# A change to a kernel

A Trainium2 kernel in raw Bass. Each change is traced through the code before it is run; then its result is given, and at the end why.

## The inputs

From the reference program:

~~~python
D_MODEL = 1024
BATCH = 1
SEQ = 1024
DEPTH = 2
POOL_WINDOWS = (2, 4, 8, 16)
N_POOL_GROUPS = 4
POOL_GROUP = D_MODEL // N_POOL_GROUPS
HEAD_DIM = 64
N_HEADS = D_MODEL // HEAD_DIM
N_KV_HEADS = 4
GROUP_SIZE = N_HEADS // N_KV_HEADS
N_BRANCH = 3
CMP_LEN = 32
CMP_STRIDE = 16
CMP_HIDDEN = 4 * HEAD_DIM
SLC_LEN = 64
N_SEL = 4
WINDOW = 256
Q_BLOCK = 128
FORCED_SCORE = 1.0e4
N_BUCKETS = 32
MAX_DISTANCE = 128
D_FF = (7 * D_MODEL) // 2
N_EXPERTS = 8
TOP_K = 2
EPS = 1e-6
NEG = -1e30
TINY = 1e-30
kernel_name = "yoco_pool_nsa_moe_hybrid"
_drawn_inputs = setup_inputs
def setup_inputs(seed: int = 0) -> dict:
    key = jax.random.key(seed)
    ks = iter(jax.random.split(key, 32))
    f32 = jnp.float32
    def nrm(shape, fan_in):
        return jax.random.normal(next(ks), shape, f32) * (fan_in ** -0.5)
    def gain(shape):
        return 1.0 + 0.05 * jax.random.normal(next(ks), shape, f32)
    n_a = DEPTH // 2
    n_b = DEPTH - n_a
    n_dense = (DEPTH + 1) // 2
    n_moe = DEPTH // 2
    HD = N_HEADS * HEAD_DIM
    return {
        "x": jax.random.normal(next(ks), (BATCH, SEQ, D_MODEL), f32),
        "rel_bias": 0.5 * jax.random.normal(next(ks), (N_BUCKETS, N_HEADS), f32),
        "norm_mix": gain((DEPTH, D_MODEL)),
        "norm_ffn": gain((DEPTH, D_MODEL)),
        "pool_w": nrm((n_a, N_POOL_GROUPS, POOL_GROUP, POOL_GROUP), POOL_GROUP),
        "pool_scale": gain((n_a, D_MODEL)),
        "norm_kv": gain((D_MODEL,)),
        "w_kv": nrm((D_MODEL, 2 * N_BRANCH * N_KV_HEADS * HEAD_DIM), D_MODEL),
        "g_k": gain((N_BRANCH, HEAD_DIM)),
        "cmp_pos": 0.1 * jax.random.normal(next(ks), (2, CMP_LEN, HEAD_DIM), f32),
        "cmp_w1": nrm((2, CMP_LEN * HEAD_DIM, CMP_HIDDEN), CMP_LEN * HEAD_DIM),
        "cmp_w2": nrm((2, CMP_HIDDEN, HEAD_DIM), CMP_HIDDEN),
        "w_qg": nrm((n_b, D_MODEL, HD + N_BRANCH * N_HEADS), D_MODEL),
        "g_q": gain((n_b, HEAD_DIM)),
        "w_o": nrm((n_b, HD, D_MODEL), HD),
        "ffn_wg": nrm((n_dense, D_MODEL, D_FF), D_MODEL),
        "ffn_wu": nrm((n_dense, D_MODEL, D_FF), D_MODEL),
        "ffn_wd": nrm((n_dense, D_FF, D_MODEL), D_FF),
        "router": nrm((n_moe, D_MODEL, N_EXPERTS), D_MODEL),
        "moe_wg": nrm((n_moe, N_EXPERTS, D_MODEL, D_FF), D_MODEL),
        "moe_wu": nrm((n_moe, N_EXPERTS, D_MODEL, D_FF), D_MODEL),
        "moe_wd": nrm((n_moe, N_EXPERTS, D_FF, D_MODEL), D_FF),
    }
def setup_inputs(seed=0):
    import zlib
    import numpy as np
    out = dict(_drawn_inputs(seed))
    spreads = {}
    factors = {'norm_kv': 2.702, 'g_k': 4.384, 'g_q': 4.023}
    for name, (base, spread) in spreads.items():
        noise = np.random.default_rng([zlib.crc32(name.encode()), seed]).standard_normal(out[name].shape)
        drawn = base * np.exp(spread * noise) if base else spread * noise
        out[name] = __import__('jax').numpy.asarray(drawn.astype(out[name].dtype))
    for name, factor in factors.items():
        out[name] = (out[name] * factor).astype(out[name].dtype)
    return out
~~~

## The kernel

This version passes the check below. Parts that the changes do not touch are left out, as marked.

~~~python
import concourse.bass as bass
from concourse import mybir
from contextlib import ExitStack, contextmanager
F32, F32R, I32, U32 = mybir.dt.float32, mybir.dt.float32r, mybir.dt.int32, mybir.dt.uint32
ALU, ACT, AX = mybir.AluOpType, mybir.ActivationFunctionType, mybir.AxisListType
SEQ, TILES, EPS = 1024, 8, 1e-6
N_GRP, GRP = 4, 256
N_EXP = 8
N_HEADS, N_KV, DH = 16, 4, 64
N_BUCKETS = 32
NEG, LOWEST = -1e30, -3.0e38
NEAR, CB = 384, 120
# ... lines 13 to 29 left out
P = 128
D = 1024
KT = D // P
# ... lines 33 to 39 left out
def swiglu_jobs(nc, name, wgu, wd, jobs, n_jobs, gather, y_rows, ident, widths):
    CAP = -(-max(widths) // P)
    with ExitStack() as ctx:
        new_semaphore = ctx.enter_context(phase_semaphores(nc))
        def sb(n, shape, dt=F32):
            return ctx.enter_context(nc.sbuf_tensor(f"{name}_{n}", shape, dt))
        def sem(n):
            return new_semaphore(f"{name}_{n}")
# ... lines 48 to 74 left out
        s_tr, s_tr_hi, s_tr_lo = sem("tr_done"), sem("tr_hi_done"), sem("tr_lo_done")
# ... lines 76 to 305 left out
        def _(pe):
# ... lines 307 to 317 left out
            def one_job(j, W):
                def job(W):
# ... lines 320 to 356 left out
                    def down(q, b):
# ... lines 358 to 360 left out
                        for u in range(2 * tiles):
# ... lines 362 to 364 left out
                            for a in range(GROUP):
                                rows = slice(t * P, (t + 1) * P)
# ... lines 367 to 394 left out
class Chain:
    def __init__(self, eng, sem, base):
        self.eng, self.sem, self.base, self.n = eng, sem, base, 0
    def step(self, instruction):
        self.n += 1
        instruction.then_inc(self.sem, 1)
        self.eng.wait_ge(self.sem, self.base + self.n)
# ... lines 402 to 416 left out
def pool_mixer(nc, x, gain_mix, gain_ffn, pool_scale, pool_w, bands, x_mid, h_ffn, identity, ident, ffn_jobs, dense_jobs, zeros,
               k_gains, k_gain_dram, rel_bias, onehot, vec_dram):
    NB1, NK = N_BUCKETS + 1, (2 * N_KV + 1) * DH
    with ExitStack() as ctx:
        new_semaphore = ctx.enter_context(phase_semaphores(nc))
        def sb(n, shape, dt=F32):
            return ctx.enter_context(nc.sbuf_tensor(f"pool_{n}", shape, dt))
        def sem(n):
            return new_semaphore(f"pool_{n}")
# ... lines 426 to 451 left out
        def rows(dram, i):
# ... lines 453 to 608 left out
def add_norm(nc, name, a, b, gain, x_out, h_out, ident, xt_hi=None, xt_lo=None, router=None, logits=None):
    with ExitStack() as ctx:
        new_semaphore = ctx.enter_context(phase_semaphores(nc))
        def sb(n, shape, dt=F32):
            return ctx.enter_context(nc.sbuf_tensor(f"{name}_{n}", shape, dt))
        def sem(n):
            return new_semaphore(f"{name}_{n}")
        at = [sb(f"a{s}", [P, D]) for s in range(2)]
# ... lines 617 to 622 left out
        t_ps = [ctx.enter_context(nc.psum_tensor(f"{name}_t{s}", [P, KT, P], F32)) for s in range(2)]
# ... lines 624 to 637 left out
        def rows(dram, i):
# ... lines 639 to 699 left out
        def _(dve):
# ... lines 701 to 724 left out
            def finish(i, s):
                if router is None:
                    dve.wait_ge(s_hi, i + 1)
                    dve.tensor_tensor(xt_lo[:, :, bass.ds(i * P, P)], t_ps[s][:, :, :], xt_hi[:, :, bass.ds(i * P, P)],
                                      ALU.subtract).then_inc(s_lo, 1)
                else:
                    dve.wait_ge(s_l, i + 1)
                    dve.tensor_copy(logits[:, bass.ds(i, 1), :], l_ps[s][:, :].rearrange("p (a e) -> p a e", a=1)).then_inc(s_lo, 1)
# ... lines 733 to 755 left out
def project(nc, name, xt_hi, xt_lo, w, w_gain, n_chunks, out, last_cols=512, side_loads=None):
    C = 512
    with ExitStack() as ctx:
        new_semaphore = ctx.enter_context(phase_semaphores(nc))
        def sb(n, shape, dt=F32):
            return ctx.enter_context(nc.sbuf_tensor(f"{name}_{n}", shape, dt))
        def sem(n):
            return new_semaphore(f"{name}_{n}")
# ... lines 764 to 768 left out
        ot = [sb(f"o{s}", [P, C]) for s in range(4)]
# ... lines 770 to 772 left out
        s_gain, s_scaled, s_hi, s_lo, s_first_half, s_ready, s_copied, s_side = (
# ... lines 774 to 801 left out
        def _(act):
            if w_gain is not None:
                act.wait_ge(s_gain, 16)
            with act.Fori(0, n_chunks) as c:
                for half in range(2):
# ... lines 807 to 811 left out
                    if w_gain is not None:
                        for k in range(HK):
                            kk = half * HK + k
                            act.activation(raw[half][:, k, :], raw[half][:, k, :], ACT.Copy,
                                           scale=gains[:, bass.ds(c, 1), kk:kk + 1].rearrange("p a b -> p (a b)")
# ... lines 817 to 820 left out
        def _(dve):
            dve.sem_inc(s_lo, 2)
            dve.sem_inc(s_copied, TILES)
            def copy_out(c, i, cols=C):
                dve.wait_ge(s_ready, c * TILES + (i + 2))
                if begun(c, 1) or i >= 4:
                    dve.wait_ge(s_out[i % 4], c * 32 + 16 * (i // 4))
                dve.tensor_copy(ot[i % 4][:, 0:cols], ps[i][:, 0:cols]).then_inc(s_copied, 1)
# ... lines 829 to 846 left out
        def _(pe):
            pe.sem_inc(s_first_half, 1)
            pe.sem_inc(s_ready, 1)
            def chunk(c, cols):
                for half in range(2):
                    pe.wait_ge(s_lo, c * 2 + half + 3)
                    for i in range(TILES):
                        if half == 0:
                            pe.wait_ge(s_copied, c * TILES + (i + 1))
                        for k in range(HK):
                            kk = half * HK + k
                            rows = slice(i * P, (i + 1) * P)
# ... lines 859 to 869 left out
def project_heads(nc, x_mid, y_ffn, w_kvq, w_gate, chunk_gains, k_gain, ident, x1, qkv, kt_dram, qt_dram, gates, raw, w_lo1,
                  side_loads, late_loads):
    C, NC = 512, 5
# ... lines 873 to 875 left out
    with ExitStack() as ctx:
        new_semaphore = ctx.enter_context(phase_semaphores(nc))
        def sb(n, shape, dt=F32):
            return ctx.enter_context(nc.sbuf_tensor(f"kvq_{n}", shape, dt))
        def sem(n):
            return new_semaphore(f"kvq_{n}")
# ... lines 882 to 885 left out
        at, bt = work[0:2], work[2:4]
        st, tout = work[0:2], work[2:4]
        ot_pair = sb("o", [P, 2, C])
        ot = [ot_pair[:, s, :] for s in range(2)]
# ... lines 890 to 898 left out
        t_ps = [ctx.enter_context(nc.psum_tensor(f"kvq_t{s}", [P, KT, P], F32)) for s in range(2)]
# ... lines 900 to 912 left out
        def rows(dram, i):
# ... lines 914 to 1088 left out
        def _(dve):
# ... lines 1090 to 1187 left out
            dve.tensor_scalar(gates[:, :, :], gates[:, :, :], 1.0, None, ALU.add).then_inc(s_gate_sum, 1)
            dve.wait_ge(s_gate_sum, 1)
            dve.reciprocal(gates[:, :, :], gates[:, :, :]).then_inc(s_gates, 1)
        @block.tensor
        def _(pe):
# ... lines 1193 to 1214 left out
            def transpose_heads(n):
# ... lines 1216 to 1219 left out
                for j in range(8):
                    part = k_view(m % 2)[:, j // 2, 2 * (j % 2):2 * (j % 2) + 2, :] if n < 3 * TILES else q_view(m % 2)[:, j, :, :]
# ... lines 1222 to 1250 left out
def compress_keys(nc, zrow, first_w1, pos, w1, w2, kc_gain, ident, kct, vc):
    NBL = 64
    with ExitStack() as ctx:
        new_semaphore = ctx.enter_context(phase_semaphores(nc))
        def sb(n, shape, dt=F32):
            return ctx.enter_context(nc.sbuf_tensor(f"cmp_{n}", shape, dt))
        def sem(n):
            return new_semaphore(f"cmp_{n}")
        MP = SEQ // 2
# ... lines 1260 to 1271 left out
        t_ps = [ctx.enter_context(nc.psum_tensor(f"cmp_t{s}", [P, MP], F32)) for s in range(4)]
        h_ps = [ctx.enter_context(nc.psum_tensor(f"cmp_h{s}", [P, N_KV, NBL], F32)) for s in range(2)]
        o_ps = [ctx.enter_context(nc.psum_tensor(f"cmp_o{s}", [NBL, N_KV, DH], F32)) for s in range(2)]
        s_const, s_half, s_zero = sem("const"), sem("half"), sem("zero")
        s_tr, s_zt, s_blk, s_h, s_hid, s_o, s_fin = (sem(n) for n in ("tr", "zt", "blk", "h", "hid", "o", "fin"))
        s_chain, s_pool, s_ss, s_rs, s_norm, s_st, s_ktr = (
            sem(n) for n in ("chain", "pool", "ss", "rs", "norm", "st", "ktr"))
# ... lines 1279 to 1281 left out
        def _(sp):
# ... lines 1283 to 1285 left out
            sp.dma_start(kg[:, :], kc_gain.to_broadcast([NBL, DH])).then_inc(s_const, 16)
        @block.gpsimd
        def _(pool):
# ... lines 1289 to 1293 left out
            row_rstd(pool, Chain(pool, s_pool, 0), ss[:, :], ss[:, :], DH, minus_half[:, :]).then_inc(s_rs, 1)
        @block.scalar
        def _(act):
            act.dma_start(w1s[1][:, :, :], w1[1].rearrange("(l p) n -> p l n", p=P)).then_inc(s_w1, 16)
            for z in range(2):
                for g in range(N_KV):
                    act.wait_ge(s_tr, z * N_KV + g + 1)
                    act.copy(zt[z][:, g, 0:MP], t_ps[g][:, :]).then_inc(s_zt, 1)
# ... lines 1302 to 1306 left out
            for a in range(2):
                act.copy(kst[:, :, a, :], kc[:, :, :]).then_inc(s_st, 1)
            act.wait_ge(s_ktr, 1)
            for g in range(N_KV):
                for copy in range(2):
                    act.copy(kct[:, g, copy * NBL:(copy + 1) * NBL], t_ps[g][:, 0:NBL]).then_inc(s_fin, 1)
            act.wait_ge(s_fin, 2 * N_KV)
        @block.vector
        def _(dve):
# ... lines 1316 to 1333 left out
            chain.step(dve.tensor_tensor(kc[:, :, :], kc[:, :, :],
                                         ss[:, :].rearrange("p (h a) -> p h a", a=1).to_broadcast([NBL, N_KV, DH]), ALU.mult))
            dve.tensor_tensor(kc[:, :, :], kc[:, :, :],
                              kg[:, :].rearrange("p (a d) -> p a d", a=1).to_broadcast([NBL, N_KV, DH]), ALU.mult).then_inc(s_norm, 1)
        @block.tensor
        def _(pe):
            for z in range(2):
                for g in range(N_KV):
                    if z == 1:
                        pe.wait_ge(s_zt, g + 1)
                    for m in range(MP // P):
                        last = pe.transpose(t_ps[g][:, m * P:(m + 1) * P], zrow[z][:, m, g, :, :].rearrange("p l d -> p (l d)"), ident)
                    last.then_inc(s_tr, 1)
# ... lines 1347 to 1362 left out
            for z in range(2):
                pe.wait_ge(s_hid, z * 2 + 2)
                for g in range(N_KV):
                    for n in range(2):
                        last = pe.matmul(o_ps[z][:, g, :], hidT[z][:, n, g, :], w2s[:, z, n, :], start=(n == 0), stop=(n == 1))
                last.then_inc(s_o, 1)
            pe.wait_ge(s_st, 2)
            for g in range(N_KV):
                last = pe.transpose(t_ps[g][:, 0:NBL], kst[:, g, :, :].rearrange("p a d -> p (a d)"), ident[0:NBL, 0:NBL])
            last.then_inc(s_ktr, 1)
def bias_tables(eng, part, parts, bias_vec, win, win_mask, cmpb, done):
    rows = range(P * part // parts, P * (part + 1) // parts)
    for q in rows:
        eng.dma_start(win[q:q + 1, :, P:3 * P], bias_vec[:, 127 - q:127 - q + 2 * P].rearrange("(a h) n -> a h n", a=1)
                      ).then_inc(done, 16)
    if part + 1 < parts:
        return len(rows)
    eng.dma_start(win[:, :, 0:P], win_mask.rearrange("p (a n) -> p a n", a=1).to_broadcast([P, N_HEADS, P])).then_inc(done, 16)
# ... lines 1381 to 1383 left out
    return len(rows) + 9
def attend(nc, qkv, kt_dram, qt_dram, kt, kct, vc, gates, win, cmpb, sel_const, row_valid, ident, ot_dram, side_store):
    with ExitStack() as ctx:
        new_semaphore = ctx.enter_context(phase_semaphores(nc))
        def sb(n, shape, dt=F32):
            return ctx.enter_context(nc.sbuf_tensor(f"att_{n}", shape, dt))
        def sem(n):
# ... lines 1391 to 1424 stand in the diff
            for b in range(8):
                order.append(("unit", u, b))
                if u % 4 == 1 and b % 2 and u // 4 + 1 < TILES:
                    order.append(("cmp", u // 4 + 1, b // 2))
        number = {step: n for n, step in enumerate(order)}
        def cmp_step(i, g):
            return number["cmp", i, g]
        def unit_step(u, b):
            return number["unit", u, b]
        def key_tiles(u):
            i = u // 4
            w0 = max(0, i - 2)
            return ([("cmp", 0, 0)] + [("win", (t - i + 2) * P, t) for t in range(w0, i + 1)]
                    + [("slc", t * P, t) for t in range(i + 1)])
        first_pt = [0]
        for u in range(4 * TILES):
            first_pt.append(first_pt[-1] + len(key_tiles(u)))
# ... lines 1442 to 1453 stand in the diff
            def load_q(i):
                sp.dma_start(qt[i % 2][:, :, :].bitcast(F32), qt_dram[i * P:(i + 1) * P, :].rearrange("p (h t) -> p h t", t=P)
# ... lines 1456 to 1463 stand in the diff
            for u in range(4 * TILES):
                i, g = divmod(u, 4)
# ... lines 1466 to 1486 stand in the diff
                pool.wait_ge(s_sel, i - 1)
                if n >= 2:
                    v, q = divmod(n - 2, R)
                    pool.wait_ge(s_sread, unit_step(v + 8, 2 * q) + 1)
                pool.tensor_tensor(near[n % 2][:, :].rearrange("p (b c) -> p b c", c=DH),
# ... lines 1492 to 1542 stand in the diff
            exp_cmp(0)
            for i in range(TILES):
                for g in range(N_KV):
                    u = 4 * i + g
                    if g == 2 and i + 1 < TILES:
                        exp_cmp(i + 1)
                    for b in range(8):
                        k = 8 * u + b
                        if b % 2 == 0:
                            p = p_slc[u % 2][:, b // 2, 0:(i + 1) * P]
# ... lines 1553 to 1592 stand in the diff
            def cmp_max(i):
                pc = p_cmp[i % 2]
                dve.wait_ge(s_sread, cmp_step(i, 3) + 1)
                chain.step(dve.tensor_reduce(c_min[:, :], pc[:, :, :], AX.X, ALU.min))
                dve.tensor_tensor(pc[:, :, :], pc[:, :, :], bc(c_min[:, :], NBL), ALU.subtract).then_inc(s_cready, 1)
            def cmp_scale(i):
                pc = p_cmp[i % 2]
                dve.wait_ge(s_cexp, i + 1)
                chain.step(dve.tensor_reduce(c_rs[:, :], pc[:, :, :], AX.X, ALU.add))
                chain.step(dve.reciprocal(c_rs[:, :], c_rs[:, :]))
                if i == 0:
# ... lines 1604 to 1613 stand in the diff
                chain.step(dve.scalar_tensor_tensor(out=imp[:, :, :], in0=fours[:, :, :, 3], scalar=0.5, in1=imp[:, :, :],
# ... lines 1615 to 1620 stand in the diff
                chain.step(dve.tensor_reduce(top[:, :], imp[:, :, :], AX.X, ALU.max))
                chain.step(dve.tensor_tensor(pick[:, :, :], imp[:, :, :], bc(top[:, :], NSB), ALU.is_equal))
                chain.step(dve.tensor_tensor(pick[:, :, :], pick[:, :, :], per_group(2 * TILES), ALU.mult))
                chain.step(dve.tensor_reduce(top[:, :], pick[:, :, :], AX.X, ALU.max))
                chain.step(dve.tensor_tensor(pick[:, :, :], pick[:, :, :], bc(top[:, :], NSB), ALU.is_equal))
                chain.step(dve.tensor_tensor(pick[:, :, :], pick[:, :, :], per_group(TILES + i), ALU.add))
                dve.tensor_scalar(sel[i % 2][:, :, :], pick[:, :, :], 1.0, NEG, ALU.subtract, ALU.mult).then_inc(s_sel, 1)
                dve.wait_ge(s_sel, i - 1)
            def add_bias(u, b):
                i, g = divmod(u, 4)
                r, k, n = b // 2, 8 * u + b, unit_step(u, b)
                c = k % 8
# ... lines 1633 to 1639 stand in the diff
                if b % 2 or i < 2:
                    if b % 2:
                        lo = max(0, 2 - i) * P
                        out, keys = p_win[u % 2][:, r, lo:3 * P], 3 * P - lo
                    else:
                        keys = (i + 1) * P
                        out = p_slc[u % 2][:, r, 0:keys]
                    dve.tensor_tensor_reduce(out, win[:, h, 3 * P - keys:3 * P], ps[:, 0:keys], 1.0, -LOWEST,
                                             ALU.add, ALU.min, neg_max[:, c:c + 1]).then_inc(s_sread, 1)
                else:
                    far = (i - 1) * P
                    out = p_slc[u % 2][:, r, :]
                    chain.step(dve.tensor_tensor_reduce(
                        out[:, 0:far].rearrange("p (b c) -> p b c", c=DH), bc(sel[i % 2][:, g, 0:2 * i - 2], DH),
                        ps[:, 0:far].rearrange("p (b c) -> p b c", c=DH), 1.0, -LOWEST, ALU.add, ALU.min, far_min[:, c:c + 1]))
                    m = (u - 8) * R + r
                    dve.wait_ge(s_near, m + 1)
                    dve.tensor_tensor_reduce(out[:, far:far + 2 * P], near[m % 2][:, :], ps[:, far:far + 2 * P], 1.0,
                                             far_min[:, c:c + 1], ALU.add, ALU.min, neg_max[:, c:c + 1]).then_inc(s_sread, 1)
            for g in range(N_KV):
                cmp_bias(0, g)
            cmp_max(0)
            cmp_scale(0)
            for i in range(TILES):
                for g in range(N_KV):
# ... lines 1665 to 1672 stand in the diff
                            if g == 1 and b == 7:
                                cmp_max(i + 1)
# ... lines 1675 to 1690 stand in the diff
                if n >= 2:
                    pe.wait_ge(s_sread, n - 1)
            def cmp_scores(i, g):
                n = cmp_step(i, g)
                free_scores(n)
                for r in range(R):
                    last = pe.matmul(s_ps[n % 2][:, r * P:(r + 1) * P], qt[i % 2][:, 4 * g + r, :].bitcast(F32), kct[:, g, :],
                                     start=True, stop=True)
                last.then_inc(s_scores, 1)
            def scores(u, b):
                i, g = divmod(u, 4)
                n = unit_step(u, b)
                free_scores(n)
                if g == 0 and b == 0:
                    pe.wait_ge(s_keys, i + 1)
                q = qt[i % 2][:, 4 * g + b // 2, :]
                t0 = max(0, i - 2) * P if b % 2 else 0
                for c0 in range(t0, (i + 1) * P, 512):
                    c1 = min(c0 + 512, (i + 1) * P)
                    for hl in range(2):
                        last = pe.matmul(s_ps[n % 2][:, c0 - t0:c1 - t0], q, kt[:, 4 * (b % 2) + g, hl, c0:c1],
# ... lines 1712 to 1755 stand in the diff
                    if y == 0:
                        pe.wait_ge(s_qt[x % 2], 16 * (x // 2 + 1))
                    cmp_scores(x, y)
                else:
                    scores(x, y)
                if waiting:
                    values_part(*waiting)
# ... lines 1763 to 1771 stand in the diff
        raw = [ctx.enter_context(nc.sbuf_tensor(f"split_raw{s}", [P, SEQ], F32)) for s in range(4)]
        s_in = [new_semaphore(f"split_in{s}") for s in range(4)]
        s_hi, s_lo = (new_semaphore(f"split_{n}") for n in ("hi", "lo"))
        block = ctx.enter_context(nc.Block())
        @block.sync
        def _(sp):
            for k in range(KT):
# ... lines 1779 to 1782 left out
        def _(act):
            for k in range(KT):
                act.wait_ge(s_in[k % 4], 16 * (k // 4 + 1))
                act.copy(xt_hi[:, k, :], raw[k % 4][:, :]).then_inc(s_hi, 1)
# ... lines 1787 to 1791 left out
def route(nc, logits, consts, before, token_ids, slots, weights, jobs, slot_tokens):
    E3 = LONGEST * N_EXP
    NR = MAX_JOBS + 1
    with ExitStack() as ctx:
        new_semaphore = ctx.enter_context(phase_semaphores(nc))
        def sb(n, shape, dt=F32):
            return ctx.enter_context(nc.sbuf_tensor(f"route_{n}", shape, dt))
        def sem(n):
            return new_semaphore(f"route_{n}")
        te = [P, TILES, N_EXP]
        con = sb("con", [P, ROUTE_CONSTS])
        lower, ones = sb("lower", [P, P]), sb("ones", [P, P])
# ... lines 1804 to 1819 left out
        at, pick = sb("at", [P, NR, E3]), sb("pick", [P, NR, E3])
        records = sb("records", [P, 64])
        c_ps = ctx.enter_context(nc.psum_tensor("route_c", te, F32))
        r_ps = ctx.enter_context(nc.psum_tensor("route_r", te, F32))
        s_in, s_one, s_both, s_mm, s_chain, s_low, s_exp, s_slots, s_zero, s_zeroed, s_scatter, s_jobs = (
            sem(n) for n in ("in", "one", "both", "mm", "chain", "low", "exp", "slots", "zero", "zeroed", "scatter", "jobs"))
# ... lines 1826 to 1837 left out
        def _(pool):
            pool.memset(zero[:, :], 0).then_inc(s_zero, 1)
            pool.memset(ones[:, :], 1.0).then_inc(s_one, 1)
# ... lines 1841 to 1849 left out
        def _(act):
            act.wait_ge(s_low, 1)
            act.activation(ratio[:, :], low[:, :], ACT.Exp).then_inc(s_exp, 1)
        @block.tensor
        def _(pe):
# ... lines 1855 to 1857 left out
            pe.matmul(c_ps[:, :, :], ones[:, :], both[:, :, :], start=True, stop=True).then_inc(s_mm, 1)
            pe.matmul(r_ps[:, :, :], lower[:, :], both[:, :, :], start=True, stop=True).then_inc(s_mm, 1)
        @block.vector
        def _(dve):
# ... lines 1862 to 1883 left out
            dve.wait_ge(s_exp, 1)
# ... lines 1885 to 1939 left out
def combine(nc, x, y, slots, weights, out):
    with ExitStack() as ctx:
        new_semaphore = ctx.enter_context(phase_semaphores(nc))
        S = 3
# ... lines 1944 to 1967 left out
        def _(dve):
            for i in range(TILES):
# ... lines 1970 to 1972 left out
                for choice, yt in enumerate((y1, y2)):
                    dve.scalar_tensor_tensor(out=xt[s][:, :], in0=yt[s][:, :], scalar=weights[:, choice, i:i + 1], in1=xt[s][:, :],
                                             op0=ALU.mult, op1=ALU.add).then_inc(s_sum, 1)
# ... lines 1976 to 1984 left out
def trunk(nc, x, onehot, rel_bias, gain_mix0, gain_ffn0, gain_ffn1, pool_w, pool_scale, chunk_gains, w_kvq, w_gate, k_gains,
          cmp_pos, cmp_w1, cmp_w2, w_o, ffn_wgu, ffn_wd, router, moe_wgu, moe_wd, bands, identity, win_mask,
          sel_const, row_valid, route_const, before, token_ids, ffn_jobs, out):
    def dram(name, shape, dt=F32):
        return nc.dram_tensor(name, shape, dt, kind="Internal").ap()
    x_mid, h_ffn, y_ffn, x1 = (dram(n, [SEQ, D]) for n in ("x_mid", "h_ffn", "y_ffn", "x1"))
    qkv = dram("qkv", [SEQ, 6 * 512])
# ... lines 1992 to 1998 left out
    with ExitStack() as whole:
        def sb(stack, name, shape, dt=F32):
            return stack.enter_context(nc.sbuf_tensor(name, shape, dt))
        ident_t = sb(whole, "ident", [P, P])
        ident = ident_t[:, :]
# ... lines 2004 to 2007 left out
        def zero_rows(sp, u):
            sp.dma_start(y_moe.rearrange("(p s) (a d) -> p s a d", p=P, a=4)[:, u, :, :],
                         zeros[:, :].rearrange("p (a d) -> p a d", a=1).to_broadcast([P, 4, D // 4])).then_inc(s_y_zeroed, 16)
# ... lines 2011 to 2017 left out
        with ExitStack() as att:
            win = sb(att, "win", [P, N_HEADS, 3 * P])
            cmpb = sb(att, "cmpb", [P, N_HEADS, CB])
            gates = sb(att, "gates", [P, TILES, 3 * N_HEADS])
            kct = sb(att, "kct", [P, N_KV, P])
            vc = sb(att, "vc", [P // 2, N_KV, DH])
            with ExitStack() as early:
# ... lines 2025 to 2028 left out
                def compress_inputs(sp, done):
                    for z in range(2):
                        rows = qkv[:, z * 256:(z + 1) * 256].rearrange("(m p l) (g d) -> p m g l d", p=P, l=2, d=DH)
# ... lines 2032 to 2042 left out
            kt = sb(att, "kt", [P, 2 * N_KV, 2, SEQ], F32R)
# ... lines 2044 to 2082 left out
def shape_constants():
# ... lines 2084 to 2087 left out
        last = N_BUCKETS - 1
# ... lines 2089 to 2104 left out
    sel = np.zeros((P, 2 * TILES + 1, nsb), f)
    blk = np.arange(nsb)[None, :]
    for i in range(TILES):
        own = 2 * i + np.arange(P)[:, None] // 64
# ... lines 2109 to 2131 left out
def kernel(x, rel_bias, norm_mix, norm_ffn, pool_w, pool_scale, norm_kv, w_kv, g_k, cmp_pos, cmp_w1, cmp_w2, w_qg, g_q,
# ... lines 2133 to 2163 left out
    for name in _INS:
        v = np.ascontiguousarray(arrays[name])
        ins[f"in_{name}"] = v
        args.append(nc.dram_tensor(f"in_{name}", v.shape, mybir.dt.from_np(v.dtype), kind="ExternalInput").ap())
# ... lines 2168 to 2171 left out
~~~

## The check

Each version is built for the chip and then run in the instruction-level simulator with its race detector on. The run must end, and the outputs must be finite and agree with the reference within bounds. A version can fail by a data race, a semaphore race, a deadlock, NaN or inf, wrong values, a read of memory that it has not written, or a refusal by the build. The simulator fills memory that was never written with NaN and refuses most reads of bytes that still belong to an earlier tile.

## Change 1, to the kernel above

~~~diff
--- before.py
+++ after.py
@@ -1391,34 +1391,35 @@
             return new_semaphore(f"att_{n}")
         R = N_HEADS // N_KV
         NBL, NSB = 64, 16
-        vs, vw = sb("vs", [P, TILES, N_KV * DH]), sb("vw", [P, TILES, N_KV * DH])
+        vs, vw = sb("vs", [P, TILES, N_KV, DH + 1]), sb("vw", [P, TILES, N_KV, DH + 1])
         qt = [sb(f"qt{s}", [P, N_HEADS, P], F32R) for s in range(2)]
         p_slc = [sb(f"p_slc{s}", [P, R, SEQ]) for s in range(2)]
         p_win = [sb(f"p_win{s}", [P, R, 3 * P]) for s in range(2)]
         p_cmp = [sb(f"p_cmp{s}", [P, N_HEADS, NBL]) for s in range(2)]
         shares = sb("shares", [P, N_HEADS, NBL])
         near = [sb(f"near{s}", [P, 2 * P]) for s in range(2)]
-        pt = [sb(f"pt{s}", [P, R, P]) for s in range(4)]
+        pt = [sb(f"pt{s}", [P, R, P]) for s in range(3)]
         ot = [sb(f"ot{s}", [P, 2, P]) for s in range(2)]
-        far_min, neg_max, sums, scale = sb("far_min", [P, 8]), sb("neg_max", [P, 8]), sb("sums", [P, 8]), sb("scale", [P, 8])
+        far_min, neg_max = sb("far_min", [P, 8]), sb("neg_max", [P, 8])
         c_min, c_rs = sb("c_min", [P, N_HEADS]), sb("c_rs", [P, N_HEADS])
-        c_scale = [sb(f"c_scale{s}", [P, N_HEADS]) for s in range(2)]
+        share_of = [sb(f"share_of{s}", [P, N_HEADS, 3]) for s in range(2)]
+        inverse = sb("inverse", [P, 2, 2, 2])
+        branches, o_sum = sb("branches", [P, R, 3, DH]), sb("o_sum", [P, R, DH])
         group_p = sb("group_p", [P, N_KV, NBL])
         imp, pick, top = sb("imp", [P, N_KV, NSB]), sb("pick", [P, N_KV, NSB]), sb("top", [P, N_KV])
         sel = [sb(f"sel{s}", [P, N_KV, NSB]) for s in range(2)]
         consts = sb("consts", [P, 2 * TILES + 1, NSB])
-        valid, minus_one = sb("valid", [P, 1]), sb("minus_one", [P, 1])
+        valid = sb("valid", [P, 1])
         s_ps = [ctx.enter_context(nc.psum_tensor(f"att_s{s}", [P, SEQ], F32)) for s in range(2)]
         t_ps = [ctx.enter_context(nc.psum_tensor(f"att_t{s}", [P, R, P], F32)) for s in range(2)]
-        o_ps = [ctx.enter_context(nc.psum_tensor(f"att_o{s}", [P, 512], F32)) for s in range(2)]
+        o_ps = ctx.enter_context(nc.psum_tensor("att_o", [P, 2, 512], F32))
+        o_parts = o_ps[:, :, 0:6 * (DH + 1)].rearrange("p k (r b c) -> p k r b c", b=3, c=DH + 1)
         s_const, s_qt = sem("const"), [sem(f"qt{s}") for s in range(2)]
-        s_kt, s_keys, s_values = sem("kt"), sem("keys"), sem("values")
-        s_scores, s_sread, s_exp, s_scale, s_slc_scaled, s_win_scaled = (
-            sem(n) for n in ("scores", "sread", "exp", "scale", "slc_scaled", "win_scaled"))
-        s_cready, s_cexp, s_cscale, s_cscaled, s_sel, s_near = (
-            sem(n) for n in ("cready", "cexp", "cscale", "cscaled", "sel", "near"))
-        s_tr, s_pt_act, s_pt_dve, s_pv, s_oevac = (sem(n) for n in ("tr", "pt_act", "pt_dve", "pv", "oevac"))
-        s_chain, s_inverse, s_ot_out = sem("chain"), sem("inverse"), [sem(f"ot_out{s}") for s in range(2)]
+        s_kt, s_keys, s_ones = sem("kt"), sem("keys"), sem("ones")
+        s_scores, s_sread, s_exp = (sem(n) for n in ("scores", "sread", "exp"))
+        s_cready, s_cexp, s_sel, s_near = (sem(n) for n in ("cready", "cexp", "sel", "near"))
+        s_tr, s_copied, s_pv, s_weighed, s_summed = (sem(n) for n in ("tr", "copied", "pv", "weighed", "summed"))
+        s_chain, s_adding, s_ot_out = sem("chain"), sem("adding"), [sem(f"ot_out{s}") for s in range(2)]
         block = ctx.enter_context(nc.Block())
         order = [("cmp", 0, g) for g in range(N_KV)]
         for u in range(4 * TILES):
@@ -1442,12 +1443,24 @@
         def part(u, b0):
             n, b = len(key_tiles(u)), max(b0, 2)
             return range(first_pt[u] + n * (b - 2) // 6, first_pt[u] + n * (b - 1) // 6) if b0 >= 2 else range(0)
+        UNITS = 4 * TILES
+        turns = []
+        for u in range(UNITS):
+            for b in range(8):
+                turns.extend(("p", m) for m in part(u, b))
+                if b == 5 and u:
+                    turns.append(("out", u - 1))
+        turns.append(("out", UNITS - 1))
+        turn_of = {turn: e for e, turn in enumerate(turns)}
         @block.sync
         def _(sp):
             def load_keys(i):
                 sp.dma_start(kt[:, :, :, i * P:(i + 1) * P].bitcast(F32), kt_dram[i * P:(i + 1) * P, :]
                              .rearrange("p (h l t) -> p h l t", l=2, t=P)).then_inc(s_kt, 16)
-                sp.wait_ge(s_kt, 16 * (i + 1))
+                for v, at in ((vs, 768), (vw, 1280)):
+                    sp.dma_start(v[:, i, :, 0:DH], qkv[i * P:(i + 1) * P, at:at + N_KV * DH].rearrange("p (g n) -> p g n", n=DH)
+                                 ).then_inc(s_kt, 16)
+                sp.wait_ge(s_kt, 48 * (i + 1))
                 sp.sem_inc(s_keys, 1)
             sp.dma_start(consts[:, :, :], sel_const).then_inc(s_const, 16)
             sp.dma_start(valid[:, :], row_valid).then_inc(s_const, 16)
@@ -1456,8 +1469,6 @@
                              ).then_inc(s_qt[i % 2], 16)
             load_q(0)
             load_keys(0)
-            sp.dma_start(vs[:, :, :], qkv[:, 768:1024].rearrange("(i p) n -> p i n", p=P)).then_inc(s_values, 16)
-            sp.dma_start(vw[:, :, :], qkv[:, 1280:1536].rearrange("(i p) n -> p i n", p=P)).then_inc(s_values, 16)
             load_q(1)
             for i in range(1, TILES):
                 load_keys(i)
@@ -1466,21 +1477,15 @@
                 if g == 2 and i + 2 < TILES:
                     sp.wait_ge(s_scores, unit_step(4 * i + 3, 7) + 1)
                     load_q(i + 2)
-                sp.wait_ge(s_oevac, u + 1)
+                sp.wait_ge(s_copied, turn_of["out", u] + 1)
                 sp.dma_start(ot_dram[:, 2 * g:2 * g + 2, i * P:(i + 1) * P], ot[u % 2][:, :, :]).then_inc(s_ot_out[u % 2], 16)
                 side_store(sp, u)
             for s in range(2):
                 sp.wait_ge(s_ot_out[s], 16 * 2 * TILES)
         @block.gpsimd
         def _(pool):
-            inverses = Chain(pool, s_inverse, 1)
-            pool.memset(minus_one[:, :], -1.0).then_inc(s_inverse, 1)
-            pool.wait_ge(s_inverse, 1)
-            def scale_cmp(i):
-                pool.wait_ge(s_cscale, i + 1)
-                pool.tensor_tensor(p_cmp[i % 2][:, :, :], p_cmp[i % 2][:, :, :],
-                                   c_scale[i % 2][:, :].rearrange("p (h a) -> p h a", a=1).to_broadcast([P, N_HEADS, NBL]),
-                                   ALU.mult).then_inc(s_cscaled, 1)
+            for v in (vs, vw):
+                pool.memset(v[:, :, :, DH:DH + 1], 1.0).then_inc(s_ones, 1)
             def near_bias(u, r):
                 i, g = divmod(u, 4)
                 n = (u - 8) * R + r
@@ -1492,51 +1497,41 @@
                                    win[:, 4 * g + r, P:3 * P].rearrange("p (b c) -> p b c", c=DH),
                                    sel[i % 2][:, g, 2 * i - 2:2 * i + 2].rearrange("p (b a) -> p b a", a=1).to_broadcast([P, 4, DH]),
                                    ALU.add).then_inc(s_near, 1)
-            def finish(k):
-                u, b = divmod(k, 8)
-                i, g = divmod(u, 4)
-                pool.wait_ge(s_exp, k + 1)
-                if k >= 8:
-                    pool.wait_ge(s_win_scaled if b % 2 else s_slc_scaled, (k - 8) // 2 + 1)
-                at, c = (4 * g + b // 2) * 3 + 1 + b % 2, slice(k % 8, k % 8 + 1)
-                inverses.step(pool.tensor_tensor(sums[:, c], sums[:, c], minus_one[:, :], ALU.pow))
-                pool.tensor_tensor(scale[:, c], gates[:, i, at:at + 1], sums[:, c], ALU.mult).then_inc(s_scale, 1)
-            scale_cmp(0)
-            for i in range(TILES):
-                for g in range(N_KV):
-                    u = 4 * i + g
-                    for b in range(8):
-                        if i >= 2 and b % 2 == 0:
-                            near_bias(u, b // 2)
-                        if b or u:
-                            finish(8 * u + b - 1)
-                        if g == 2 and b == 2 and i + 1 < TILES:
-                            scale_cmp(i + 1)
-            finish(8 * 4 * TILES - 1)
+            def add_branches(u):
+                pool.wait_ge(s_weighed, u + 1)
+                if u:
+                    pool.wait_ge(s_tr, turn_of["out", u - 1] + 1)
+                pool.tensor_tensor(o_sum[:, :, :], branches[:, :, 0, :], branches[:, :, 1, :], ALU.add).then_inc(s_adding, 1)
+                pool.wait_ge(s_adding, u + 1)
+                pool.tensor_tensor(o_sum[:, :, :], o_sum[:, :, :], branches[:, :, 2, :], ALU.add).then_inc(s_summed, 1)
+            for u in range(UNITS):
+                for r in range(R):
+                    if u >= 8:
+                        near_bias(u, r)
+                    if r == 1 and u >= 2:
+                        add_branches(u - 2)
+            add_branches(UNITS - 2)
+            add_branches(UNITS - 1)
         @block.scalar
         def _(act):
-            def copy_pt(m):
-                act.wait_ge(s_tr, m + 1)
-                if m >= 4:
-                    act.wait_ge(s_pv, m - 3)
+            def copy_turn(turn):
+                e = turn_of[turn]
+                act.wait_ge(s_tr, e + 1)
+                kind, m = turn
+                if kind == "out":
+                    if m >= 2:
+                        act.wait_ge(s_ot_out[m % 2], 16 * (m // 2))
+                    act.copy(ot[m % 2][:, :, :], t_ps[e % 2][:, 0:2, :]).then_inc(s_copied, 1)
+                    return
+                if m >= 3:
+                    act.wait_ge(s_pv, m - 2)
                 rows = NBL if m in first_pt else P
-                act.copy(pt[m % 4][0:rows, :, :], t_ps[m % 2][0:rows, :, :]).then_inc(s_pt_act, 1)
-            def scale_slc(k):
-                u, b = divmod(k, 8)
-                p = p_slc[u % 2][:, b // 2, 0:(u // 4 + 1) * P]
-                act.wait_ge(s_scale, k + 1)
-                act.mul(p, p, scale[:, k % 8:k % 8 + 1]).then_inc(s_slc_scaled, 1)
-            def copy_out(u):
-                act.wait_ge(s_pv, first_pt[u + 1])
-                if u >= 2:
-                    act.wait_ge(s_ot_out[u % 2], 16 * (u // 2))
-                act.copy(ot[u % 2][:, :, :], o_ps[u % 2][:, 0:2 * P].rearrange("p (a q) -> p a q", a=2)).then_inc(s_oevac, 1)
+                act.copy(pt[m % 3][0:rows, :, :], t_ps[e % 2][0:rows, :, :]).then_inc(s_copied, 1)
             def values_part(u, b):
                 for m in part(u, b):
-                    if m == first_pt[u] + 1 and u >= 1:
-                        copy_out(u - 1)
-                    if m % 2 == 0:
-                        copy_pt(m)
+                    copy_turn(("p", m))
+                if b == 5 and u:
+                    copy_turn(("out", u - 1))
             def exp_cmp(i):
                 act.wait_ge(s_cready, i + 1)
                 act.activation(p_cmp[i % 2][:, :, :], p_cmp[i % 2][:, :, :], ACT.Exp, scale=-1.0).then_inc(s_cexp, 1)
@@ -1553,40 +1548,37 @@
                         else:
                             p = p_win[u % 2][:, b // 2, max(0, 2 - i) * P:3 * P]
                         act.wait_ge(s_sread, unit_step(u, b) + 1)
-                        if k >= 8:
-                            act.wait_ge(s_scale, k - 7)
-                        act.activation(p, p, ACT.Exp, scale=-1.0, bias=neg_max[:, k % 8:k % 8 + 1],
-                                       accum_out=sums[:, k % 8:k % 8 + 1]).then_inc(s_exp, 1)
-                        if b % 2 and k >= 3:
-                            scale_slc(k - 3)
+                        act.activation(p, p, ACT.Exp, scale=-1.0, bias=neg_max[:, k % 8:k % 8 + 1]).then_inc(s_exp, 1)
                         if u:
                             values_part(u - 1, b)
-            scale_slc(8 * 4 * TILES - 2)
             for b in range(8):
-                values_part(4 * TILES - 1, b)
-            copy_out(4 * TILES - 1)
+                values_part(UNITS - 1, b)
+            copy_turn(("out", UNITS - 1))
         @block.vector
         def _(dve):
             dve.wait_ge(s_const, 32)
             chain = Chain(dve, s_chain, 0)
             def bc(ap, n):
                 return ap.rearrange("p (h a) -> p h a", a=1).to_broadcast([P, ap.shape[1], n])
-            def copy_pt(m):
-                dve.wait_ge(s_tr, m + 1)
-                if m >= 4:
-                    dve.wait_ge(s_pv, m - 3)
-                rows = NBL if m in first_pt else P
-                dve.tensor_copy(pt[m % 4][0:rows, :, :], t_ps[m % 2][0:rows, :, :]).then_inc(s_pt_dve, 1)
-            def scale_win(k):
-                u, b = divmod(k, 8)
-                p = p_win[u % 2][:, b // 2, max(0, 2 - u // 4) * P:3 * P]
-                dve.wait_ge(s_scale, k + 1)
-                dve.tensor_scalar(p, p, scale[:, k % 8:k % 8 + 1], None, ALU.mult).then_inc(s_win_scaled, 1)
+            def weigh(u):
+                i, g = divmod(u, 4)
+                own = slice(4 * g, 4 * g + 4)
+                shares_of = share_of[i % 2][:, own, :]
+                dve.wait_ge(s_pv, first_pt[u + 1])
+                chain.step(dve.reciprocal(inverse[:, :, :, :], o_parts[:, :, :, 1:3, DH]))
+                chain.step(dve.tensor_tensor(shares_of[:, :, 1:3], inverse[:, :, :, :].rearrange("p k r b -> p (k r) b"),
+                                             gates[:, i, 12 * g:12 * g + 12].rearrange("p (h b) -> p h b", b=3)[:, :, 1:3], ALU.mult))
+                if u:
+                    dve.wait_ge(s_summed, u)
+                dve.tensor_tensor(branches[:, :, :, :].rearrange("p (k r) b c -> p k (r b) c", k=2),
+                                  o_ps[:, :, 0:6 * (DH + 1)].rearrange("p k (n c) -> p k n c", c=DH + 1)[:, :, :, 0:DH],
+                                  shares_of.rearrange("p (k r) b -> p k (r b)", k=2).rearrange("p k (n a) -> p k n a", a=1)
+                                  .to_broadcast([P, 2, 6, DH]), ALU.mult).then_inc(s_weighed, 1)
             def cmp_bias(i, g):
                 n = cmp_step(i, g)
                 dve.wait_ge(s_scores, n + 1)
                 if i >= 2 and g == 0:
-                    dve.wait_ge(s_tr, first_pt[4 * (i - 1)])
+                    dve.wait_ge(s_tr, turn_of["p", first_pt[4 * (i - 1)] - 1] + 1)
                 hs = slice(4 * g, 4 * g + 4)
                 dve.tensor_tensor(p_cmp[i % 2][:, hs, :], s_ps[n % 2][:, 0:4 * P].rearrange("p (r c) -> p r c", c=P)[:, :, 0:NBL],
                                   cmpb[:, hs, 56 - 8 * i:56 - 8 * i + NBL], ALU.add).then_inc(s_sread, 1)
@@ -1604,10 +1596,9 @@
                     chain.step(dve.tensor_scalar(c_rs[:, :], c_rs[:, :], valid[:, 0:1], None, ALU.mult))
                 if i >= 2:
                     chain.step(dve.tensor_tensor(shares[:, :, :], pc[:, :, :], bc(c_rs[:, :], NBL), ALU.mult))
-                    dve.wait_ge(s_cscaled, i - 1)
-                dve.tensor_tensor(c_scale[i % 2][:, :], c_rs[:, :],
-                                  gates[:, i, :].rearrange("p (h b) -> p h b", b=3)[:, :, 0], ALU.mult).then_inc(s_cscale, 1)
-            def select_blocks(i):
+                chain.step(dve.tensor_tensor(share_of[i % 2][:, :, 0], c_rs[:, :],
+                                             gates[:, i, :].rearrange("p (h b) -> p h b", b=3)[:, :, 0], ALU.mult))
+            def block_scores(i):
                 chain.step(dve.tensor_reduce(group_p[:, :, :], shares[:, :, :].rearrange("p (g r) c -> p g c r", r=R), AX.X, ALU.add))
                 fours = group_p[:, :, :].rearrange("p g (j c) -> p g j c", c=4)
                 chain.step(dve.tensor_reduce(imp[:, :, :], fours[:, :, :, 0:3], AX.X, ALU.add))
@@ -1615,6 +1606,7 @@
                                                     op0=ALU.mult, op1=ALU.add))
                 chain.step(dve.scalar_tensor_tensor(out=imp[:, :, 1:NSB], in0=fours[:, :, 0:NSB - 1, 3], scalar=0.5,
                                                     in1=imp[:, :, 1:NSB], op0=ALU.mult, op1=ALU.add))
+            def select_blocks(i):
                 def per_group(row):
                     return consts[:, row:row + 1, :].to_broadcast([P, N_KV, NSB])
                 chain.step(dve.tensor_tensor(imp[:, :, :], imp[:, :, :], per_group(i), ALU.add))
@@ -1633,7 +1625,7 @@
                 ps = s_ps[n % 2]
                 dve.wait_ge(s_scores, n + 1)
                 if u >= 2 and b == 0:
-                    dve.wait_ge(s_tr, first_pt[u - 1])
+                    dve.wait_ge(s_tr, turn_of["p", first_pt[u - 1] - 1] + 1)
                 if k >= 8:
                     dve.wait_ge(s_exp, k - 7)
                 h = 4 * g + r
@@ -1665,8 +1657,8 @@
                     u = 4 * i + g
                     for b in range(8):
                         add_bias(u, b)
-                        if b % 2 and 8 * u + b >= 3:
-                            scale_win(8 * u + b - 2)
+                        if b == 1 and u >= 2:
+                            weigh(u - 2)
                         if i + 1 < TILES:
                             if g == 1 and b % 2:
                                 cmp_bias(i + 1, b // 2)
@@ -1675,16 +1667,11 @@
                             if g == 2 and b == 1:
                                 cmp_scale(i + 1)
                             if g == 2 and b == 4 and i + 1 >= 2:
+                                block_scores(i + 1)
+                            if g == 2 and b == 6 and i + 1 >= 2:
                                 select_blocks(i + 1)
-                        if u:
-                            for m in part(u - 1, b):
-                                if m % 2:
-                                    copy_pt(m)
-            scale_win(8 * 4 * TILES - 1)
-            for b in range(8):
-                for m in part(4 * TILES - 1, b):
-                    if m % 2:
-                        copy_pt(m)
+            weigh(UNITS - 2)
+            weigh(UNITS - 1)
         @block.tensor
         def _(pe):
             def free_scores(n):
@@ -1712,44 +1699,61 @@
                                          start=(hl == 0), stop=(hl == 1))
                 last.then_inc(s_scores, 1)
             def of(m):
-                u = max(x for x in range(4 * TILES) if first_pt[x] <= m)
+                u = max(x for x in range(UNITS) if first_pt[x] <= m)
                 return u, key_tiles(u)[m - first_pt[u]]
+            def free_turn(e):
+                if e >= 2:
+                    pe.wait_ge(s_copied, e - 1)
             def transpose_p(m):
                 u, (branch, col, t) = of(m)
                 i, g = divmod(u, 4)
+                e = turn_of["p", m]
                 if branch == "cmp":
-                    pe.wait_ge(s_cscaled, i + 1)
-                    pe.wait_ge(s_slc_scaled, 4 * u + 4)
-                    pe.wait_ge(s_win_scaled, 4 * u + 4)
-                if m >= 2:
-                    pe.wait_ge(s_pt_dve if m % 2 else s_pt_act, m // 2)
+                    pe.wait_ge(s_cexp, i + 1)
+                elif branch == "win" and col == max(0, 2 - i) * P:
+                    pe.wait_ge(s_exp, 8 * u + 8)
+                free_turn(e)
                 for r in range(R):
                     if branch == "cmp":
-                        last = pe.transpose(t_ps[m % 2][0:NBL, r, :], p_cmp[i % 2][:, 4 * g + r, :], ident)
+                        last = pe.transpose(t_ps[e % 2][0:NBL, r, :], p_cmp[i % 2][:, 4 * g + r, :], ident)
                     else:
                         p = (p_win if branch == "win" else p_slc)[u % 2]
-                        last = pe.transpose(t_ps[m % 2][:, r, :], p[:, r, col:col + P], ident)
+                        last = pe.transpose(t_ps[e % 2][:, r, :], p[:, r, col:col + P], ident)
                 last.then_inc(s_tr, 1)
             def values(m):
                 u, (branch, col, t) = of(m)
                 g = u % 4
-                pe.wait_ge(s_pt_dve if m % 2 else s_pt_act, m // 2 + 1)
-                start, stop = m == first_pt[u], m + 1 == first_pt[u + 1]
+                pe.wait_ge(s_copied, turn_of["p", m] + 1)
                 if m == 0:
-                    pe.wait_ge(s_values, 32)
-                if start and u >= 2:
-                    pe.wait_ge(s_oevac, u - 1)
+                    pe.wait_ge(s_ones, 2)
+                if m == first_pt[u] and u:
+                    pe.wait_ge(s_weighed, u)
                 rows = NBL if branch == "cmp" else P
-                v = vc[:, g, :] if branch == "cmp" else (vw if branch == "win" else vs)[:, t, g * DH:(g + 1) * DH]
-                for parity in range(2):
-                    last = pe.matmul(o_ps[u % 2][parity * DH:(parity + 1) * DH, 0:2 * P].rearrange("p (a q) -> p a q", a=2), v,
-                                     pt[m % 4][0:rows, parity:R:2, :], start=start, stop=stop)
+                v = vc[:, g, :] if branch == "cmp" else (vw if branch == "win" else vs)[:, t, g, :]
+                at = {"cmp": 0, "slc": 1, "win": 2}[branch]
+                for r in range(R):
+                    last = pe.matmul(o_parts[:, r // 2, r % 2, at, 0:DH if branch == "cmp" else DH + 1], pt[m % 3][0:rows, r, :], v,
+                                     start=(r % 2 == 0 and m == first_pt[u]), stop=(r % 2 == 1 and m + 1 == first_pt[u + 1]))
                 last.then_inc(s_pv, 1)
+            def turn_out(u):
+                e = turn_of["out", u]
+                free_turn(e)
+                pe.wait_ge(s_summed, u + 1)
+                for a in range(2):
+                    last = pe.transpose(t_ps[e % 2][:, a, :], o_sum[:, 2 * a:2 * a + 2, :].rearrange("p r c -> p (r c)"), ident)
+                last.then_inc(s_tr, 1)
+            def values_end(u):
+                for m in range(first_pt[u + 1] - 2, first_pt[u + 1]):
+                    values(m)
             def values_part(u, b):
+                if b == 0 and u:
+                    values_end(u - 1)
                 for m in part(u, b):
                     transpose_p(m)
-                    if m >= 2:
+                    if m - 2 >= first_pt[u]:
                         values(m - 2)
+                if b == 5 and u:
+                    turn_out(u - 1)
             waiting = None
             for kind, x, y in order:
                 if kind == "cmp":
@@ -1763,9 +1767,9 @@
                 waiting = (x - 1, y) if kind == "unit" and x else None
             values_part(*waiting)
             for b in range(8):
-                values_part(4 * TILES - 1, b)
-            values(first_pt[-1] - 2)
-            values(first_pt[-1] - 1)
+                values_part(UNITS - 1, b)
+            values_end(UNITS - 1)
+            turn_out(UNITS - 1)
 def split_rows(nc, src, xt_hi, xt_lo):
     with ExitStack() as ctx:
         new_semaphore = ctx.enter_context(phase_semaphores(nc))
~~~

### Trace

1. The diff, hunk by hunk.
- Allocations: `vs`/`vw` become [P,8,4,65]. `pt` drops to 3 slots. `sums`, `scale`, `c_scale`, `minus_one` go. `share_of`, `inverse`, `branches`, `o_sum` arrive. `o_ps` becomes one [P,2,512] tensor with view `o_parts`. Semaphores are renamed.
- `turns`/`turn_of`: a joint order of P transposes and output transposes on `t_ps`.
- sync: V rows load per tile on `s_kt` (48 per tile), and output waits on `s_copied`.
- gpsimd: memset of the ones columns, then `near_bias` and `add_branches`. Scaling is removed.
- scalar: exp without accumulation or scaling, and `copy_turn` takes every copy.
- vector: `weigh` replaces scaling and copies. `cmp_scale` writes `share_of[..., 0]`. The selection is split in two.
- tensor: P is stationary and V moving, with `turn_out` and `values_end`.

2. Space. PSUM: `s_ps` 4 banks, `t_ps` 2, `o_ps` 2, so 8 of 8.
SBUF growth: +256 (V), -2048 (`pt`), -196 (old small tiles), +384, +32, +3072, +1024 = +2524 bytes.
Total of printed tiles: `win` 24576, `cmpb` 7680, `gates` 1536, `kct` 2048, `vc` 1024, `kt` 65536 make 102400. `qt` 16384, `p_slc` 32768, `p_win` 12288, `p_cmp` 8192, `shares` 4096, `near` 2048, `pt` 6144, `ot` 2048 bring 186368. V 16640, `branches` 3072, `o_sum` 1024 and about 3764 of small tiles bring 210868. `ident` 512 and a likely 1024 for `zeros` give about 212404, against about 212,800 (about 208 KiB) after the scratch described by the Trainium skill's SBUF page. It fits on printed lines by about 0.4 KiB. Other whole-kernel tiles lie in left-out lines, so this stays a residual risk.

3. PSUM accumulation. Does one start per bank break the six regions? At m = `first_pt[u]` (cmp), r=0 starts bank 0 and r=2 starts bank 1. r=1 and r=3 have start False, their bits are clear, and they overwrite. The first win and slc matmuls also overwrite, then add. The Trainium skill's PSUM page gives exactly this idiom: first_mm only on the first matmul in the bank, with disjoint columns. Output spans all 128 partitions, so all quadrants are cleared. Column 64 of branch 0 is never written; `reciprocal` reads only `1:3` there and the multiply reads `0:DH`. No unwritten read.

4. Matmul shapes. lhsT `pt[m % 3][0:rows, r, :]` is [64 or 128,128]. `v` is `vc` [64,64] or `vs[:, t, g, :]` [128,65]. The output is 64 or 65 columns, and 390 columns fit one bank. The ones column yields the row sum. Ones come from pool memset; `s_ones` reaches 2 by two increments, and m=0 waits for 2. DMAs write only `0:DH`, disjoint bytes. V tile i is covered by `wait_ge(s_kt, 48 * (i + 1))`, then `s_keys`, on which the PE waits in `scores` before any value of tile i.

5. Arithmetic. Old scales used gate index 1+b%2 with b even slc, b odd win; the new `at` has slc 1, win 2, and gates `12*g` split as (h,b). They agree. Normalising after P·V is equal to doing so before, and every slc/win sum is at least 1 since the extreme score gives exp(0). For cmp, `c_rs` times gate 0 goes to share 0, with `valid` applied at i=0. `p_cmp` is now transposed unscaled after `s_cexp`.
Output: old partition parity*64+d, column a is head 2a+parity; transposing `o_sum[:, 2a:2a+2, :]` gives the same layout.

6. Operand legality in `weigh`. `o_ps` view: three free dims (512, 65, 1), sizes 2, 6, 64. `shares_of` merges r and b contiguously, then steps 0 over 64. `branches` is contiguous. One PSUM input, the rest SBUF. Three free dims match the 3-D tensor_tensor layout. `reciprocal` reads [2,2,2] with steps 512, 195, 65. Pool touches only SBUF in `add_branches`.

7. Turn ring. PE `free_turn(e)` waits `s_copied >= e-1`, so turn e-2 was copied by ACT. The PE places `turn_out(u-1)` after `part(u,5)`, ACT does the same, and `turns` lists it so. First trips: unit 0 has m=0..2 (cmp, win, slc), unit 1 m=3..5. `part` covers b=2..7 completely. In each unit, values(first) comes after transpose first+2, and the last two come in `values_end` at the next unit's b=0. Hence `s_pv` counts in m order.
Slot reuse: ACT copying m=3 waits `s_pv` 1, i.e. values(0), which used slot 0. For m=first+1 the need is values(first-2), issued by `values_end` before any transpose of this unit. No cycle.

8. Do P tiles survive until transposed? `add_bias(u,0)` waits for turn of p `first_pt[u-1]-1`, the last of unit u-2. The PE runs part(u-2,7) before scores(u,1), so the wait can end. `cmp_bias(i)` waits for the last p of unit 4(i-1)-1, the last reader of that `p_cmp` slot. The `s_exp` wait `8*u+8` sits on the first win tile: columns 256, 128, 0 for i=0, 1, 2+, all matching `key_tiles`.

9. Weigh/add/turn cycle, middle u=10. DVE runs `weigh(10)` at unit 12 b=1. It needs values of 10 finished: `values_end(10)` runs in values_part(11,0), after scores(12,1), which is already issued for that add_bias. It needs `s_summed` 10, i.e. add_branches(9), issued by pool in unit 11. Pool's add_branches(10) in unit 12 follows near(12,1), which needs s_sread of (11,6), and needs turn_out(9), done in values_part(10,5) at unit 11. near(12,2) follows it, needed by add_bias(12,4), after weigh(10). turn_out(10) comes after scores(12,6). PE values(first of 11) comes after scores(12,3) and waits `s_weighed` 11, i.e. weigh(10). All close.
Tail: weigh(30) needs values_end(30) in values_part(31,0). add_branches(31) needs out 30, in values_part(31,5). turn_out(31) is last. It ends.

10. Buffer hazards. `o_ps`: next unit's first matmul waits `s_weighed` u, so no bank is shared in time. `branches`: guarded by `s_summed`. `o_sum`: by the turn of out u-1, and the two adds by `s_adding`. `ot`: by `s_ot_out` 16*(m//2), with sync waiting on the exact turn count, all from ACT. `share_of`: written by chained steps; `cmp_scale(i+1)` in unit 4i+2 follows `weigh(4i-1)` of unit 4i+1 on the same FIFO queue, with many chained steps between. `inverse` is read by a chained step.

11. Is load_q late? Sync at u=4i+2 has waited for out 4i+1, copied in unit 4i+3, then for scores(4i+3,7). cmp_scores(i+2,0) comes in unit 4i+5. In time. Selection at b=6 of unit 4i+2 still precedes near_bias of 4i+4.

12. Weighing. No fault is found. The riskiest access is the start=False writes into `o_parts`, closed by the single start per bank at `m == first_pt[u]` after `s_weighed`. The remaining doubt is SBUF space in left-out lines. The forecast is that it passes.

Verdict before the run: it passes the check (chance of passing: 83 in 100).

### Result

The version passed the check. It also gave the right result on a Trainium2 chip.

## Why change 1 passed

A near version failed with a data race:

~~~text
RaceCondition: Single-core race (core 0)
WRITE(att_p_slc1) without proper synchronization with prior op READ(att_p_slc1) which is PE instruction #5886, but this WRITE is only synchronized with PE instructions through #5885.
Prior Instruction I-9832 :  PE Matmult wait:S[att_copied]>=5 out=[dt.float32@att_t0_set:[[512, 128], [1, 128]]] in=[dt.float32@ident_set:[[128, 128], [1, 128]], dt.float32@att_p_slc1_set:[[4096, 128], [1, 128]]] start_tensor_calc=True stop_tensor_calc=True is_transpose=True tile_size=(128, 128) tile_position=(0, 0) 
[cut]
~~~

From that version to this one:

~~~diff
--- before.py
+++ after.py
@@ -1579,5 +1579,5 @@
                 dve.wait_ge(s_scores, n + 1)
                 if i >= 2 and g == 0:
-                    dve.wait_ge(s_tr, first_pt[4 * (i - 1)])
+                    dve.wait_ge(s_tr, turn_of["p", first_pt[4 * (i - 1)] - 1] + 1)
                 hs = slice(4 * g, 4 * g + 4)
                 dve.tensor_tensor(p_cmp[i % 2][:, hs, :], s_ps[n % 2][:, 0:4 * P].rearrange("p (r c) -> p r c", c=P)[:, :, 0:NBL],
@@ -1626,5 +1626,5 @@
                 dve.wait_ge(s_scores, n + 1)
                 if u >= 2 and b == 0:
-                    dve.wait_ge(s_tr, first_pt[u - 1])
+                    dve.wait_ge(s_tr, turn_of["p", first_pt[u - 1] - 1] + 1)
                 if k >= 8:
                     dve.wait_ge(s_exp, k - 7)
~~~

The easiest place to break was the reuse of the score buffers. `s_tr` used to count P transposes only; now `turn_out` increments it too, so a count of P tiles no longer marks a P transpose.

Key tiles per unit are 3 at i=0, and the turns run p0, p1, p2, p3, p4, out0, p5. `add_bias(3, 0)` rewrites `p_slc[1]`, whose last reader is p5 (unit 1, slc), turn 6. The near version waited for `first_pt[2]` = 6, which ends at out0, turn 5. This version waits for `turn_of["p", 5] + 1` = 7.

The message fits exactly. The unordered read is of `att_p_slc1`, writes `att_t0` (6 % 2 = 0) and waits `att_copied` >= 5, which is `free_turn(6)`. The write was synchronised only through PE instruction #5885, one short. The message cuts off the writer, so `add_bias(3, 0)` is likely.

`cmp_bias` had the same stale count. At i=2 it was still harmless: `first_pt[4]` = 12 where `turn_of["p", 11] + 1` is 15, but the last reader of `p_cmp[0]` is the cmp tile p9, turn 11, which 12 covers. At i=3 that count alone fell short: `first_pt[8]` = 32, while the last reader of `p_cmp[1]`, p27, is turn 33 and needs 34; the wait on `s_scores` for cmp_scores(3,0), which the PE issues after p27, still orders the pair. No message shows that pair.

Deciding rule, from message and code: where a write relies on a semaphore's count to come after a read, it must wait for an increment that follows the last read, in the semaphore's own count.

The trace in hindsight. Step 8 decided it: `add_bias` waits for the "last of unit u-2" and `cmp_bias` for the last P turn of unit 4(i-1)-1. For `add_bias` it names the right reader but never sets the turn count beside the P count, 7 against 6 at u=3. For `cmp_bias` it calls the last P turn the last reader of the `p_cmp` slot, which is false: that turn is a slc tile, and the last reader is the unit's first tile, the cmp one. The wait on the later turn is stronger than needed, so it is still safe.

Step 9: "PE values(first of 11) comes after scores(12,3)". Unit 11 has 7 key tiles, its third is transposed in `values_part(11, 4)`, and that runs after scores(12,5); `weigh(10)` still comes first.

Step 2 rested on left-out lines for the remaining whole-kernel tiles. The pass settles that space doubt, and for the check and the chip run the shared-bank starts of step 3.

To carry over. When a new kind of instruction starts to increment an existing semaphore, recompute every wait on it in the combined order, and check by hand the first buffer reuse after the new increment.
